# A change to a kernel

A Trainium2 kernel in raw Bass. Each change is traced through the code before it is run; then its result is given, and at the end why.

## The inputs

From the reference program:

~~~python
D_MODEL = 1024
BATCH = 1
SEQ = 512
DEPTH = 1
GRID_W = 64
N_MEM = 256
D_HYENA = 512
HYENA_GROUPS = 8
HYENA_ORDER = 2
SHORT_CONV = 3
FILTER_BANDS = 16
FILTER_EMB = 1 + 2 * FILTER_BANDS
FILTER_FF = 64
DECAY_TARGET = 1e-2
FAST_DECAY_PCT = 0.3
SLOW_DECAY_PCT = 1.5
N_Q_HEADS = 8
N_KV_HEADS = 2
HEAD_DIM = 64
D_ATTN = N_Q_HEADS * HEAD_DIM
D_KV = N_KV_HEADS * HEAD_DIM
Q_BLOCK = 128
ROPE_THETA = 10000.0
D_MIX = D_HYENA + D_ATTN
D_IN = (HYENA_ORDER + 1) * D_HYENA + D_ATTN + 2 * D_KV
MEM_HEADS = 4
MEM_HEAD_DIM = 128
D_MEM_ATTN = MEM_HEADS * MEM_HEAD_DIM
N_GROUPS = 4
EXPERTS_PER_GROUP = 4
N_EXPERTS = N_GROUPS * EXPERTS_PER_GROUP
TOP_K = 2
D_EXPERT = 512
EPS = 1e-6
kernel_name = 'hybrid_hyena_gqa_hmoe_encoder'
~~~

The reference program's inputs, by name, type and shape:

~~~text
x: float32 [1, 512, 1024]
mem: float32 [1, 256, 1024]
norm_mix: float32 [1, 1024]
w_in: float32 [1, 1024, 2304]
hyena_short_w: float32 [1, 3, 1536]
hyena_short_b: float32 [1, 1536]
filt_w1: float32 [1, 33, 64]
filt_b1: float32 [1, 64]
filt_w2: float32 [1, 64, 64]
filt_b2: float32 [1, 64]
filt_w3: float32 [1, 64, 2048]
filt_sin_freq: float32 [1, 2, 64]
hyena_skip: float32 [1, 2, 512]
attn_q_norm: float32 [1, 64]
attn_k_norm: float32 [1, 64]
out_norm_hyena: float32 [1, 512]
out_norm_attn: float32 [1, 512]
w_out: float32 [1, 1024, 1024]
norm_xattn: float32 [1, 1024]
norm_mem: float32 [1, 1024]
w_q_mem: float32 [1, 1024, 512]
w_k_mem: float32 [1, 1024, 512]
w_v_mem: float32 [1, 1024, 512]
mem_q_norm: float32 [1, 128]
mem_k_norm: float32 [1, 128]
w_o_mem: float32 [1, 512, 1024]
norm_moe: float32 [1, 1024]
w_router_grp: float32 [1, 1024, 4]
b_router_grp: float32 [1, 4]
w_router_exp: float32 [1, 1024, 16]
b_router_exp: float32 [1, 16]
w_gate: float32 [1, 16, 1024, 512]
w_up: float32 [1, 16, 1024, 512]
w_down: float32 [1, 16, 512, 1024]
~~~

## The kernel

This version passes the check below. Parts that the changes do not touch are left out, as marked.

~~~python
from contextlib import ExitStack
import numpy as np
import concourse.bass as bass
from concourse import mybir
F32 = mybir.dt.float32
F32R = mybir.dt.float32r
I32 = mybir.dt.int32
ALU = mybir.AluOpType
ACT = mybir.ActivationFunctionType
AX = mybir.AxisListType
P = 128
T, D = 512, 1024
# ... lines 13 to 15 left out
CH = 512
CT = CH // P
# ... lines 18 to 52 left out
def psum_jobs():
# ... lines 54 to 56 left out
    def spec(o, f):
        return [("spec", o, f, c) for c in range(4)]
    jobs += [("mk", j) for j in range(MT)] + [("hT", 0, k) for k in range(KT)] + filt(0, range(4))
    jobs += [("mv", j) for j in range(MT)]
    jobs += spec(0, 0) + filt(1, (0, 1)) + spec(0, 1) + filt(1, (2, 3))
    jobs += [("u", c) for c in range(4)] + [("l1", 0)] + spec(1, 0) + spec(1, 1)
    jobs += [("zT", 0, k) for k in range(4)] + [("u", c) for c in range(4, 8)] + [("l1", 1)]
    for o in range(2):
        jobs += ([("zT", o, k) for k in range(4)] if o else []) + [("fwd", o, f, c) for f in range(2) for c in range(4)]
        jobs += [("u", c) for c in range(8, 12)] if o == 0 else [(key, i) for key in ("q", "kv") for i in range(TT)]
# ... lines 67 to 71 left out
    for s in range(-2, n):
# ... lines 73 to 78 left out
        if s in HR_STEPS:
            jobs += [("hr", HR_STEPS.index(s))]
# ... lines 81 to 95 left out
def build(nc, a, out, xn_dram, y_dram):
    with ExitStack() as ctx:
        base = nc.sbuf_base + (-nc.sbuf_base) % 64
        used = []
        def at(name, kb, shape, dt=F32):
            return nc.alloc_sbuf_tensor_at(name, shape, dt, offset=base + int(kb * KB))
        fence = ctx.enter_context(nc.sbuf_tensor("fence", [P, 205 * 256], F32))
        w_raw = [at(f"w_raw{s}", 4 * s, [P, 1024]) for s in range(NSLOT)]
        w_lo = [at(f"w_lo{s}", 4 * s, [P, 1024], F32R) for s in range(NSLOT)]
        w_hi = [at(f"w_hi{s}", 12 + 4 * s, [P, 1024], F32R) for s in range(NSLOT)]
        sum_diff1 = at("sum_diff1", 24, [P, 2, 4, CH])
        qkv = at("qkv", 24, [P, TT, 768])
        rope_tmp = at("rope_tmp", 36, [P, 640])
        mk = at("mk", 40, [P, MT, 512])
        mv = at("mv", 44, [P, MT, 512])
        hT_hi = at("hT_hi", 48, [P, KT, T], F32R)
        hT_lo = at("hT_lo", 64, [P, KT, T], F32R)
        hT = at("hT", 48, [P, KT, T])
        memT_hi = at("memT_hi", 80, [P, KT, NM], F32R)
        memT_lo = at("memT_lo", 88, [P, KT, NM], F32R)
        w3 = [at("w3_sum", 96, [P, 2, CH]), at("w3_diff", 100, [P, 2, CH])]
        x_in = at("x_in", 120, [P, TT, D])
        mem_raw = at("mem_raw", 136, [P, MT, D])
        w1 = at("w1", 144, [FB, FF])
        w2 = at("w2", 144.5, [FF, FF])
        zemb = at("zemb", 146, [FB, T])
        a1 = at("a1", 148, [FF, T])
        a2 = at("a2", 150, [P, T])
        u = at("u", 80, [P, 12, T])
        dft = at("dft", 104, [P, 2, 4, HALF])
        idft = at("idft", 112, [P, 2, 4, HALF])
        spec = at("spec", 120, [P, 2, 2, 4, CH])
        decay = at("decay", 152, [P, 4, CH])
        zt = at("zt", 152, [P, 4, CH])
        q_sq = at("q_sq", 152, [P, TT, 512])
        ep = at("ep", 160, [P, 4, CH])
        mlp_arg = at("mlp_arg", 172, [FF, T])
        mlp_k = at("mlp_k", 174, [FF, T])
        l1sum = [at("l1sum0", 168, [P, CH]), at("l1sum1", 170, [P, CH])]
        fabs = [at("fabs0", 172, [P, 2, CH]), at("fabs1", 140, [P, 2, CH])]
        ab = at("ab", 168, [P, 4, CH])
# ... lines 137 to 143 stand in the diff
        kT = at("kT", 88, [P, NKV, 2, T], F32R)
        v_hi = at("v_hi", 192, [P, TT, NKV * HD], F32R)
        v_lo = at("v_lo", 194, [P, TT, NKV * HD], F32R)
        mkT = at("mkT", 168, [P, MH, NM])
        x2 = at("x2", 120, [P, TT, D])
        yT_hi = at("yT_hi", 136, [P, KT, T], F32R)
        yT_lo = at("yT_lo", 64, [P, KT, T], F32R)
        att = at("att", 152, [P, TT, 512])
        pr = at("pr", 48, [P, NPR, T])
        pT_hi = at("pT_hi", 56, [P, NPR, T], F32R)
        pT_lo = at("pT_lo", 72, [P, NPR, T], F32R)
        att_sq = at("att_sq", 172, [P, 512])
        inv_wide = at("inv_wide", 176, [P, TT, CT, 2, HD])
        o_sq = at("o_sq", 184, [P, TT, 512])
        y_sq = at("y_sq", 176, [P, CT, CH])
        xn = at("xn", 80, [P, TT, D])
        mq = at("mq", 152, [P, TT, 512])
        mqT = at("mqT", 160, [P, MH, T])
        mpT = at("mpT", 176, [P, MH, MT, T])
        moT_hi = at("moT_hi", 104, [P, MH, T], F32R)
        moT_lo = at("moT_lo", 112, [P, MH, T], F32R)
        slot = [at(f"slot{s}", 16 * s, [P, 4096]) for s in range(6)]
        e_hi = [at(f"e_hi{j}", 96 + 4 * j, [P, 1024], F32R) for j in range(NHI)]
        e_lo = [at(f"e_lo{s}", 16 * s, [P, 4096], F32R) for s in range(6)]
        hg = [at(f"hg{q}", 136 + 4 * q, [P, D]) for q in range(2)]
        hgT_hi = at("hgT_hi", 144, [P, KT * P], F32R)
        hgT_lo = at("hgT_lo", 148, [P, KT * P], F32R)
        sg = at("sg", 152, [P, FE])
        ga = at("ga", 154, [P, FE])
        gaT_hi = at("gaT_hi", 156, [P, FE], F32R)
        gaT_lo = at("gaT_lo", 158, [P, FE], F32R)
        eo = [at(f"eo{q}", 160 + 4 * q, [P, D]) for q in range(2)]
        g_moe = at("g_moe", 168, [P, D])
# ... lines 177 to 196 left out
        def sem(name):
            return ctx.enter_context(nc.semaphore(name))
        jobs = psum_jobs()
        number, place, uses = {}, {}, [0] * 8
        turn, first_s = 0, jobs.index(("S", 0))
        last_s = max(n for n, j in enumerate(jobs) if j[0] == "PT")
        for n, j in enumerate(jobs):
            if j[0] == "O":
                b = 6 + j[1] % 2
            else:
                number[j] = len(number)
                span = 6 if first_s <= n <= last_s else 8
                b, turn = turn % span, (turn + 1) % span
            place[j] = (b, uses[b])
            uses[b] += 1
        filled = sem("psum_filled")
        freed = [sem(f"bank{b}_freed") for b in range(8)]
        def bank(job):
            return banks[place[job][0]]
        def wait_filled(eng, job):
            eng.wait_ge(filled, number[job] + 1)
        def free(ins, job):
            ins.then_inc(freed[place[job][0]], 1)
        def wait_freed(eng, job):
            eng.wait_ge(freed[place[job][0]], place[job][1] + 1)
        def open_bank(pe, job):
            b, use = place[job]
            if use:
                pe.wait_ge(freed[b], use)
        ld = {k: sem(f"ld_{k}") for k in ("x", "mem", "cols", "rows", "rope", "ident", "mats", "iota", "w12", "w3", "zemb", "decay",
                                          "dft", "idft", "x2", "g_moe", "wr")}
        ld_back = [sem(f"rows_back{i}") for i in range(TT)]
        ring_ld = [sem(f"ring_ld{s}") for s in range(NSLOT)]
        s_wh = sem("weight_hi_ready")
        s_wl = sem("weight_lo_ready")
        ring_used = sem("ring_used")
        s_hi = sem("hi_ready")
        s_xn = sem("xn_ready")
        s_arg = sem("mlp_arg_ready")
        s_sin = sem("mlp_sin_done")
# ... lines 237 to 247 stand in the diff
        s_rms = sem("rms_ready")
        s_ms = sem("head_sums_ready")
        s_hrms = sem("head_rms_ready")
        s_abs = sem("filt_abs_ready")
        s_rope = sem("rope_ready")
        s_qhi = sem("q_hi_ready")
        s_qlo = sem("q_lo_ready")
        s_khi = sem("k_hi_ready")
        s_klo = sem("k_lo_ready")
        s_vhi = sem("v_hi_ready")
        s_vlo = sem("v_lo_ready")
        s_phi = sem("probs_hi_ready")
        s_hrec = sem("hyena_inverse_ready")
        s_hwide = sem("hyena_inverse_wide")
        s_qinv = sem("qk_norms_ready")
        s_mkn = sem("mk_normed")
        s_ysq = sem("y_square_ready")
        s_qsq = sem("q_square_ready")
        s_max = sem("score_max_ready")
        s_exp = sem("exp_done")
        s_att = sem("att_normed")
        s_yh = sem("y_hyena_ready")
        s_mqn = sem("mq_normed")
        s_mnorm = sem("mem_probs_ready")
        s_gq = sem("gq_scaled")
        s_asq = sem("probs_used")
        s_osq = sem("out_square_ready")
        s_store = sem("xn_stored")
        s_r1 = sem("route_group_logits")
        s_r2 = sem("route_group_exp")
        s_r3 = sem("route_expert_diff")
        s_r4 = sem("route_expert_exp")
        s_oh = sem("onehots_ready")
# ... lines 281 to 402 left out
            sp_.wait_ge(s_tab, 1)
            nb = sp_.value_load(e_tab[0:1, 31:32], min_val=0, max_val=MAXB - NE) + NE
            def expert_load(b, q, c):
                e = sp_.value_load(e_tab[0:1, bass.ds(b, 1)], min_val=0, max_val=NE - 1)
                sp_.wait_ge(s_used, (count(b - 2, 3), count(b - 2, 7), count(b - 1, 11))[c])
                sp_.sem_inc(waited_sp, 1)
                s = 3 * q + c
                sp_.dma_start(slot_view(s), views[c][:, bass.ds(e, 1)].rearrange("p e t n -> p (e t) n"))\
                    .then_inc(w_ld[s], 16)
            for b, q, c in ((2, 0, 0), (2, 0, 1), (3, 1, 0), (3, 1, 1), (2, 0, 2)):
                expert_load(b, q, c)
            with sp_.Fori(4, nb, 2) as b:
                for q in range(2):
                    expert_load(b + q, q, 0)
                    expert_load(b + q, q, 1)
                    expert_load(b + q - 1, 1 - q, 2)
            expert_load(nb - 1, 1, 2)
            sp_.wait_ge(s_used, count(nb, 3))
            sp_.sem_inc(waited_sp, 1)
            for q in range(2):
                sp_.wait_ge(s_sc[q], nb * 8)
            for i in range(TT):
                for r in range(2):
                    sp_.dma_start(y_back[:, r, i, :], y_dram[r * T + i * P:r * T + (i + 1) * P, :])\
                        .then_inc(ld_back[i], 16)
            for i in range(TT):
                sp_.wait_ge(s_fin, 2 * (i + 1))
                sp_.dma_start(out[0, i * P:(i + 1) * P, :], x2[:, i, :]).then_inc(s_out, 16)
            sp_.wait_ge(s_out, 16 * TT)
        @block.gpsimd
        def _(pool):
            steps = [0]
            def link(ins):
# ... lines 436 to 468 stand in the diff
            for i in range(TT):
                pool.wait_ge(s_xn, TT + 3 + i + 1)
                pool.dma_start(xn_dram[i * P:(i + 1) * P, :], xn[:, i, :]).then_inc(s_store, 16)
            pool.wait_ge(s_rec, 1)
            pool.wait_ge(s_store, 16 * TT)
            pool.wait_ge(s_tab, 1)
            def meta(b, q):
                if not isinstance(b, int) or b >= 2:
                    pool.wait_ge(s_oa, b - 1)
                    pool.wait_ge(s_sc[q], (b - q) * 8)
                pool.tensor_copy(meta_i[:, q, 0:1], rec_sb[:, bass.ds(b, 1), 1:2].rearrange("p b c -> p (b c)"))
                pool.tensor_copy(meta_g[:, q, :], rec_sb[:, bass.ds(b, 1), 2:3].rearrange("p b c -> p (b c)"))\
                    .then_inc(s_meta, 1)
            def gather(b, q):
                if not isinstance(b, int) or b >= 2:
                    pool.wait_ge(s_t, 2 * b - 2)
                pool.tensor_copy(gather_i[:, q, :], rec_sb[:, bass.ds(b, 1), 0:1].rearrange("p b c -> p (b c)"))\
                    .then_inc(s_gi, 1)
                pool.wait_ge(s_gi, b + 1)
                pool.sem_inc(waited_pool, 1)
                pool.indirect_dma_start(hg[q][:], None, xn_dram,
                                        bass.IndirectOffsetOnAxis(ap=gather_i[:, q, :], axis=0)).then_inc(s_gath[q], 16)
            def scatter(b, q):
                pool.wait_ge(s_oa, b + 1)
                pool.wait_ge(s_meta, b + 1)
                if not isinstance(b, int) or b >= 1:
                    pool.wait_ge(s_sc[1 - q], (b + q) * 8)
                pool.sem_inc(waited_pool, 1)
                pool.indirect_dma_start(y_dram, bass.IndirectOffsetOnAxis(ap=meta_i[:, q, 0:1], axis=0),
                                        eo[q][:], None).then_inc(s_sc[q], 16)
            gather(0, 0)
            gather(1, 1)
# ... lines 501 to 507 left out
                meta(b, 0)
                gather(b + 2, 0)
                scatter(b - 1, 1)
                meta(b + 1, 1)
                gather(b + 3, 1)
                scatter(b, 0)
            scatter(nb - 1, 1)
            for q in range(2):
                pool.wait_ge(s_gath[q], (nb + 2) * 8)
        @block.scalar
        def _(act):
            steps = [0]
            def link(ins):
                steps[0] += 1
                ins.then_inc(achain, 1)
                act.wait_ge(achain, steps[0])
            def sine(j, dst):
                act.wait_ge(s_arg, j + 1)
                act.activation(dst[:], mlp_arg[:], ACT.Sin).then_inc(s_sin, 1)
            fb_flat = at("junk", 192, [P, D])[:]
            eps = small[:, 395:396]
            def rms(src, first, n, count):
                for i in range(n):
                    act.activation(fb_flat, src[:, i, :], ACT.Square, accum_out=small[:, first + i:first + i + 1])\
                        .then_inc(s_sq, 1)
                    act.wait_ge(s_sq, count - n + i + 1)
                act.activation(small[:, 16 + first:16 + first + n], small[:, first:first + n], ACT.Sqrt,
                               bias=eps, scale=1.0 / D).then_inc(s_rms, 1)
            act.wait_ge(ld["cols"], 16)
            link(act.activation(eps, col("token"), ACT.Copy, scale=0.0, bias=EPS))
            def abs_pair(o, t):
                wait_freed(act, ("filt", o, t, 0))
                wait_freed(act, ("filt", o, t, 1))
# ... lines 541 to 553 stand in the diff
                               scale=1.0 / width).then_inc(s_hrms, 1)
            def weight_hi(lo, n):
                for m in range(lo, lo + n):
                    act.wait_ge(ring_ld[m % NSLOT], 16 * (m // NSLOT + 1))
                    if m >= NSLOT:
                        wait_used(act, m - NSLOT)
                    act.activation(w_hi[m % NSLOT][:], w_raw[m % NSLOT][:], ACT.Copy).then_inc(s_wh, 1)
            def split_hi(job, dst, scale=1.0):
                wait_filled(act, job)
                act.activation(dst, bank(job)[:], ACT.Copy, scale=scale).then_inc(s_hi, 1)
            def centre_tap(lo):
                for c in range(lo, lo + 4):
                    job = ("u", c)
                    wait_filled(act, job)
                    act.activation(u[:, c, :].rearrange("p (two m) -> p two m", two=2),
                                   bank(job)[:].rearrange("p (m two) -> p two m", two=2), ACT.Identity,
                                   bias=col("short_b", c), scale=col("short_w", 12 + c)).then_inc(s_conv, 1)
            def evac(key, n, dst, scale=None):
                for j in range(n):
                    wait_filled(act, (key, j))
                    out_ = dst(j)
                    by = 1.0 if scale is None else small[:, scale + j:scale + j + 1]
                    free(act.activation(out_, bank((key, j))[:, 0:out_.shape[1]], ACT.Copy, scale=by), (key, j))
            def evac_z(o):
                for k in range(4):
                    job = ("zT", o, k)
                    wait_filled(act, job)
                    if o == 0 and k == 0:
                        wait_freed(act, ("filt", 1, 3, 1))
# ... lines 583 to 599 stand in the diff
                for c in range(2):
                    k = 2 * j + c
                    ins = act.activation(memT_hi[:, k, :], bank(job)[:, c * NM:(c + 1) * NM], ACT.Copy, scale=col("norm_mem", k))
                ins.then_inc(s_hi, 1)
            sine(0, a1)
            weight_hi(0, 3)
            act.wait_ge(ld["x"], 16 * TT)
            rms(x_in, 4, TT, TT)
            act.wait_ge(ld["mem"], 16)
            rms(mem_raw, 0, MT, TT + MT)
            act.wait_ge(s_arg, 2)
            act.activation(a2[0:FF, :], mlp_arg[:], ACT.Sin)
            act.activation(a2[FF:P, 1:T], mlp_arg[:, 1:T], ACT.Sin).then_inc(s_sin, 1)
            act.wait_ge(ld["w3"], 48)
            act.activation(w3[1][FF:P, :, :], w3[0][FF:P, :, :], ACT.Copy, scale=-1.0).then_inc(s_w3, 1)
            weight_hi(3, 1)
            for k in range(4):
                split_hi(("hT", 0, k), hT_hi[:, k, :], col("norm_mix", k))
            act.wait_ge(s_xn, TT + 1)
            evac("mk", MT, lambda j: mk[:, j, :], 16)
            for k in range(4, KT):
                split_hi(("hT", 0, k), hT_hi[:, k, :], col("norm_mix", k))
            weight_hi(4, 3)
            abs_pair(0, 0)
            abs_pair(0, 1)
            weight_hi(7, 1)
            abs_pair(0, 2)
# ... lines 627 to 643 stand in the diff
            act.wait_ge(ld["rows"], 16)
            act.activation(row("gq"), row("gq"), ACT.Copy, scale=HD ** -0.5).then_inc(s_gq, 1)
# ... lines 646 to 657 stand in the diff
                job = ("q", i)
                wait_filled(act, job)
                if i == 0:
                    wait_filled(act, ("fwd", 1, 1, 3))
                act.activation(q_sq[:, i, :], bank(job)[:], ACT.Square).then_inc(s_qsq, 1)
                free(act.activation(qkv[:, i, 0:512], bank(job)[:], ACT.Copy), job)
            weight_hi(26, 1)
            evac("kv", TT, lambda i: qkv[:, i, 512:768])
            weight_hi(27, 1)
            act.wait_ge(s_ab, 4)
            for i in range(TT):
                wait_freed(act, ("kv", i))
            act.activation(v_hi[:], qkv[:, :, 640:768], ACT.Copy).then_inc(s_vhi, 1)
            def q_split_hi(i, roped_count):
                act.wait_ge(s_rope, roped_count)
                act.activation(q_split[:, i, :, 0, :], qkv[:, i, 0:512].rearrange("p (h d) -> p h d", d=HD), ACT.Copy)\
                    .then_inc(s_qhi, 1)
            q_split_hi(0, 1)
            q_split_hi(1, 2)
            head_rms(230, TT * NKV, HD, 2)
            q_split_hi(2, 3)
            head_rms(240, TT * NQ, HD, 3)
            act.wait_ge(s_rope, 4)
            for w in (0, 2):
                ins = act.activation(k_split[:, :, :, w, :], qkv[:, :, 512:640].rearrange("p i (g d) -> p i g d", d=HD), ACT.Copy)
            ins.then_inc(s_khi, 1)
            q_split_hi(3, 5)
            weight_hi(28, 1)
            for j in range(2):
                wait_filled(act, ("mkT", j))
                free(act.activation(mkT[:, 2 * j:2 * j + 2, :].rearrange("p h m -> p (h m)"), bank(("mkT", j))[:], ACT.Copy),
                     ("mkT", j))
            for c in range(CT):
                act.wait_ge(s_z, CT + c + 1)
                act.activation(y_sq[:, c, :], u[:, c, :], ACT.Square).then_inc(s_ysq, 1)
            for h in range(NQ):
                wait_filled(act, ("qT", h))
                free(act.activation(qT[:, h, :], bank(("qT", h))[:], ACT.Copy), ("qT", h))
            for j in range(2 * NKV):
                wait_filled(act, ("kT", j))
                free(act.activation(kT[:, j // 2, j % 2, :], bank(("kT", j))[:], ACT.Copy), ("kT", j))
            job = ("hn",)
            wait_filled(act, job)
            free(act.activation(small[:, 280:312], bank(job)[:, 0:32], ACT.Sqrt, bias=eps, scale=1.0 / HD), job)
            def gqa_exp(s):
# ... lines 703 to 706 left out
                free(act.activation(pr[:, s % NPR, :], bank(("S", s))[:], ACT.Exp, bias=small[:, 100 + s:101 + s],
                                    scale=small[:, c0:c0 + 1],
                                    accum_out=small[:, 140 + s:141 + s]), ("S", s))
            def gqa_pt_hi(s):
# ... lines 711 to 713 left out
                act.activation(pT_hi[:, s % NPR, :], bank(("PT", s))[:], ACT.Copy).then_inc(s_phi, 1)
            def out_square(i):
# ... lines 716 to 718 left out
                free(act.activation(att[:, i, :], bank(job)[:], ACT.Copy), job)
# ... lines 720 to 749 left out
            for h in range(MH):
                wait_filled(act, ("mqT", h))
                free(act.activation(mqT[:, h, :], bank(("mqT", h))[:], ACT.Copy, scale=col("gmq")), ("mqT", h))
            head_rms(40, TT * MH, MHD, 5)
            act.wait_ge(s_mqn, 1)
            def mem_exp(s):
# ... lines 756 to 764 left out
                free(ins, ("MS", s))
            def mem_pt(s):
# ... lines 767 to 769 left out
                free(act.activation(mpT[:, 2 * hp:2 * hp + 2, :, i * P:(i + 1) * P],
                                    bank(job)[:].rearrange("p (h t n) -> p h t n", h=2, t=MT), ACT.Copy), job)
# ... lines 772 to 780 left out
            for k in range(0, KT, 2):
                wait_filled(act, ("hT", 2, k))
                free(act.activation(hT[:, k, :], bank(("hT", 2, k))[:], ACT.Copy, scale=col("norm_moe", k)), ("hT", 2, k))
# ... lines 784 to 788 left out
            def hi_part(b, slot_, part, j):
                if not isinstance(b, int) or count(b, j) > NHI:
                    act.wait_ge(s_used, count(b, j) - NHI)
                act.activation(e_hi[buffer(b, j)][:], slot[slot_][:, 1024 * part:1024 * (part + 1)], ACT.Copy).then_inc(s_ehi, 1)
# ... lines 793 to 798 left out
            def rows_hi(b):
                act.wait_ge(s_t, 2 * b + 2)
                for half in range(2):
                    ins = act.activation(hgT_hi[:, 512 * half:512 * (half + 1)], banks[half][:], ACT.Copy)
# ... lines 803 to 808 left out
            def actT_hi(b):
                act.wait_ge(s_at, b + 1)
                act.activation(gaT_hi[:], banks[4][:], ACT.Copy).then_inc(s_ahi, 1)
            def out_evac(b, q, used):
                act.wait_ge(s_used, used)
                act.wait_ge(s_meta, b + 1)
                act.activation(eo[q][:, 0:512], banks[5][:], ACT.Copy, scale=meta_g[:, q, :])
                act.activation(eo[q][:, 512:D], banks[6][:], ACT.Copy, scale=meta_g[:, q, :]).then_inc(s_oa, 1)
# ... lines 817 to 847 left out
        def _(dve):
            steps = [0]
            def link(ins):
                steps[0] += 1
                ins.then_inc(dchain, 1)
                dve.wait_ge(dchain, steps[0])
            def range_reduce(j):
# ... lines 855 to 861 left out
                link(dve.tensor_scalar(mlp_k[:], mlp_k[:], 12582912.0, None, ALU.subtract))
# ... lines 863 to 868 left out
            def weight_lo(lo, n):
                for m in range(lo, lo + n):
                    dve.wait_ge(s_wh, m + 1)
                    slot_ = m % NSLOT
                    dve.tensor_tensor(w_lo[slot_][:], w_raw[slot_][:], w_hi[slot_][:].bitcast(F32), ALU.subtract)\
                        .then_inc(s_wl, 1)
            def split_lo(job, dst, hi, scale):
                dve.wait_ge(s_hi, splits.index(job) + 1)
                free(dve.scalar_tensor_tensor(dst, bank(job)[:], scale, hi.bitcast(F32), ALU.mult, ALU.subtract), job)
            range_reduce(0)
            dve.wait_ge(s_arg, 1)
            free(dve.tensor_copy(small[0:1, 399:400], cols[0:1, 0:1]), ("mlp", 0))
            for j in range(KT // 2):
                job = ("memT", j)
                dve.wait_ge(s_hi, splits.index(job) + 1)
                for c in range(2):
                    k = 2 * j + c
                    ins = dve.scalar_tensor_tensor(memT_lo[:, k, :], bank(job)[:, c * NM:(c + 1) * NM], col("norm_mem", k),
                                                   memT_hi[:, k, :].bitcast(F32), ALU.mult, ALU.subtract)
                free(ins, job)
# ... lines 889 to 891 left out
            link(dve.reciprocal(small[:, 20:24], small[:, 20:24]))
            for i in range(TT):
                dve.tensor_scalar(x_in[:, i, :], x_in[:, i, :], small[:, 20 + i:21 + i], None, ALU.mult).then_inc(s_xn, 1)
            dve.wait_ge(s_rms, 2)
            dve.reciprocal(small[:, 16:18], small[:, 16:18]).then_inc(s_xn, 1)
            dve.wait_ge(s_arg, 2)
            free(dve.tensor_copy(small[0:1, 399:400], cols[0:1, 0:1]), ("mlp", 1))
            weight_lo(3, 1)
            for k in range(KT):
                split_lo(("hT", 0, k), hT_lo[:, k, :], hT_hi[:, k, :], col("norm_mix", k))
            weight_lo(4, 3)
            dve.wait_ge(ld["decay"], 16)
            def filters(o, t):
                for part_ in range(2):
                    job = ("filt", o, t, part_)
                    wait_filled(dve, job)
                    free(dve.tensor_tensor(sum_diff[o][:, part_, t, :], bank(job)[:], decay[:, t, :], ALU.mult), job)
            def l1_add(o, t):
                dve.wait_ge(s_abs, 4 * o + t + 1)
                plus, minus = fabs[t % 2][:, 0, :], fabs[t % 2][:, 1, :]
                if t == 0:
                    dve.tensor_tensor(l1sum[o][:], plus, minus, ALU.max).then_inc(s_l1, 1)
                else:
                    link(dve.tensor_tensor(plus, plus, minus, ALU.max))
                    dve.tensor_tensor(l1sum[o][:], l1sum[o][:], plus, ALU.add).then_inc(s_l1, 1)
                dve.wait_ge(s_l1, 4 * o + t + 1)
            def l1_norm(o):
                job = ("l1", o)
                wait_filled(dve, job)
                at_ = slice(60 + CT * o, 60 + CT * (o + 1))
                free(dve.tensor_scalar(small[:, at_], bank(job)[:, 0:2 * CT:2], EPS, None, ALU.add), job)
                wait_freed(dve, job)
                c0 = COLS["skip"] + CT * o
# ... lines 925 to 930 stand in the diff
                    dve.wait_ge(s_conv, c + 1)
                    pe_, po = bank(job)[:, 0::2], bank(job)[:, 1::2]
                    ue, uo = u[:, c, 0:HALF], u[:, c, HALF:T]
                    w_prev, w_next = col("short_w", c), col("short_w", 24 + c)
                    dve.scalar_tensor_tensor(ue, po, w_next, ue, ALU.mult, ALU.add)
                    link(dve.scalar_tensor_tensor(uo, pe_, w_prev, uo, ALU.mult, ALU.add))
                    dve.scalar_tensor_tensor(ue[:, 1:HALF], po[:, 0:HALF - 1], w_prev, ue[:, 1:HALF], ALU.mult, ALU.add)
                    free(dve.scalar_tensor_tensor(uo[:, 0:HALF - 1], pe_[:, 1:HALF], w_next, uo[:, 0:HALF - 1],
                                                  ALU.mult, ALU.add), job)
            for t in range(4):
                filters(0, t)
            weight_lo(7, 1)
            l1_add(0, 0)
            l1_add(0, 1)
# ... lines 945 to 953 stand in the diff
            filters(1, 3)
            l1_add(1, 2)
            l1_add(1, 3)
            weight_lo(12, 2)
# ... lines 958 to 963 stand in the diff
                return dve.tensor_reduce(ss, sq3, AX.X, ALU.add)
            for j in range(MT):
                wait_freed(dve, ("mk", j))
                ins = head_sums(mk[:, j, :].rearrange("p (h d) -> p h d", d=MHD),
                                rope_tmp[:, 0:512].rearrange("p (h d) -> p h d", d=MHD), small[:, 40 + MH * j:44 + MH * j])
                if j < MT - 1:
                    link(ins)
            ins.then_inc(s_ms, 1)
            outer_taps(4)
# ... lines 973 to 1005 stand in the diff
                    wait_filled(dve, job)
                    n = CT * o + c
                    free(dve.scalar_tensor_tensor(u[:, c, :], u[:, c, :], small[:, 72 + n:73 + n], bank(job)[:],
                                                  ALU.mult, ALU.add), job)
                    wait_freed(dve, job)
                    dve.scalar_tensor_tensor(u[:, c, :], u[:, c, :], small[:, 60 + n:61 + n], u[:, CT * (o + 1) + c, :],
                                             ALU.mult, ALU.mult).then_inc(s_z, 1)
            def qk(i):
                return qkv[:, i, 0:640].rearrange("p (h d) -> p h d", d=HD)
            def roped(i, keys_done):
                x3 = qk(i)[:, 0:NQ, :]
                t3 = rope_tmp[:, 0:NQ * HD].rearrange("p (h d) -> p h d", d=HD)
                link(dve.tensor_tensor(x3, x3, row("gq").unsqueeze(1).to_broadcast([P, NQ, HD]), ALU.mult))
                x5 = qkv[:, i, 0:NQ * HD].rearrange("p (h s w d) -> p h s w d", s=2, w=2, d=HD // 4)
                t5 = rope_tmp[:, 0:NQ * HD].rearrange("p (h s w d) -> p h s w d", s=2, w=2, d=HD // 4)
                sn = rope[:, 1, i, :].rearrange("p (s w d) -> p s w d", s=2, w=2)
                for w in range(2):
                    for s in range(2):
                        ins = dve.tensor_tensor(t5[:, :, s, w, :], x5[:, :, s, 1 - w, :],
                                                sn[:, s, w, :].unsqueeze(1).to_broadcast([P, NQ, HD // 4]), ALU.mult)
                link(ins)
                link(dve.tensor_tensor(x3, x3, rope[:, 0, i, :].unsqueeze(1).to_broadcast([P, NQ, HD]), ALU.mult))
                dve.tensor_tensor(x3, x3, t3, ALU.add).then_inc(s_rope, 1)
                dve.wait_ge(s_rope, i + 1 + keys_done)
            pointwise(0, 0)
            weight_lo(19, 1)
            pointwise(0, 1)
            weight_lo(20, 2)
            outer_taps(8)
            gated(0)
            weight_lo(22, 1)
            pointwise(1, 0)
# ... lines 1038 to 1085 left out
            def q_split_lo(i):
                dve.wait_ge(s_qhi, i + 1)
                dve.tensor_tensor(q_split[:, i, :, 1, :], qkv[:, i, 0:512].rearrange("p (h d) -> p h d", d=HD),
                                  q_split[:, i, :, 0, :].bitcast(F32), ALU.subtract).then_inc(s_qlo, 1)
# ... lines 1090 to 1099 left out
            dve.tensor_tensor(k_split[:, :, :, 1, :], qkv[:, :, 512:640].rearrange("p i (g d) -> p i g d", d=HD),
                              k_split[:, :, :, 0, :].bitcast(F32), ALU.subtract).then_inc(s_klo, 1)
            q_split_lo(3)
            dve.wait_ge(s_vhi, 1)
            dve.tensor_tensor(v_lo[:], qkv[:, :, 640:768], v_hi[:].bitcast(F32), ALU.subtract).then_inc(s_vlo, 1)
# ... lines 1105 to 1111 left out
            def hyena_norm(c):
                job = ("hr", c)
                wait_filled(dve, job)
                free(dve.scalar_tensor_tensor(u[:, c, :], u[:, c, :], col("hyena_norm", c), bank(job)[:], ALU.mult, ALU.mult), job)
# ... lines 1116 to 1120 left out
                dve.tensor_tensor(pairs(yT_lo[:, c, :]), in_time, pairs(yT_hi[:, c, :].bitcast(F32)), ALU.subtract)\
# ... lines 1122 to 1128 left out
            def gqa_lo(s):
                job = ("PT", s)
                dve.wait_ge(s_phi, s + 1)
                free(dve.tensor_tensor(pT_lo[:, s % NPR, :], bank(job)[:], pT_hi[:, s % NPR, :].bitcast(F32), ALU.subtract), job)
# ... lines 1133 to 1139 left out
            for s in range(NSEQ):
# ... lines 1141 to 1147 left out
                if s - 2 in HR_STEPS:
                    hyena_norm(HR_STEPS.index(s - 2))
# ... lines 1150 to 1161 left out
            def residual(jobkey, h):
                for i in range(TT):
# ... lines 1164 to 1166 left out
                    free(dve.tensor_tensor(xs, xs, bank(job)[:], ALU.add), job)
# ... lines 1168 to 1218 left out
            for k in range(1, KT, 2):
                job = ("hT", 2, k)
                wait_filled(dve, job)
                free(dve.tensor_scalar(hT[:, k, :], bank(job)[:], col("norm_moe", k), None, ALU.mult), job)
# ... lines 1223 to 1241 left out
            free(ins, job)
# ... lines 1243 to 1245 left out
            dve.tensor_tensor(R3(84, 4), gl, bc(R(80, 4), 4), ALU.subtract).then_inc(s_r1, 1)
            first4 = row("first4").unsqueeze(1).to_broadcast([P, TT, 4])
            def first_only(dst, x, top, scratch, scratch1):
                link(dve.tensor_tensor(dst, x, bc(top, 4), ALU.is_equal))
                link(dve.tensor_tensor(scratch, dst, first4, ALU.mult))
                link(dve.tensor_reduce(scratch1, scratch, AX.X, ALU.max))
                link(dve.tensor_tensor(dst, scratch, bc(scratch1, 4), ALU.is_equal))
# ... lines 1253 to 1267 left out
            dve.tensor_tensor(R(200, 4), R(180, 4), R(176, 4), ALU.subtract).then_inc(s_r3, 1)
# ... lines 1269 to 1296 left out
            free(dve.tensor_copy(rt[:, 1500:1628], bank(job)[:, 0:128]), job)
# ... lines 1298 to 1307 left out
            def above(dst, x, bounds, op, scratch):
                link(dve.tensor_scalar(dst, x, float(bounds[0]), None, op))
                for v in bounds[1:]:
                    link(dve.scalar_tensor_tensor(dst, x, float(v), dst, op, ALU.add))
# ... lines 1312 to 1324 left out
            link(dve.tensor_tensor(R(1060, 16), inc, ov, ALU.subtract))
            link(dve.tensor_tensor(R(1060, 16), R(1060, 16), row("expert"), ALU.subtract))
# ... lines 1327 to 1339 left out
            link(dve.tensor_tensor(vals[:, :, 1], vals[:, :, 1], places, ALU.subtract))
# ... lines 1341 to 1363 left out
            free(dve.tensor_copy(rec_sb[:, 0:MAXB, 0:3], bank(job)[:, 0:3 * MAXB].rearrange("p (c b) -> p b c", c=3)), job)
            wait_freed(dve, job)
            dve.tensor_scalar(rec_sb[:, :, 1], rec_sb[:, :, 1], col("spare"), None, ALU.add).then_inc(s_rec, 1)
            def lo_part(b, slot_, part, j):
                dve.wait_ge(s_ehi, count(b, j))
                at_ = slice(1024 * part, 1024 * (part + 1))
                dve.tensor_tensor(e_lo[slot_][:, at_], slot[slot_][:, at_], e_hi[buffer(b, j)][:].bitcast(F32), ALU.subtract)\
# ... lines 1371 to 1375 left out
            def rows_lo(b):
                dve.wait_ge(s_rhi, b + 1)
                for half in range(2):
                    at_ = slice(512 * half, 512 * (half + 1))
                    ins = dve.tensor_tensor(hgT_lo[:, at_], banks[half][:], hgT_hi[:, at_].bitcast(F32), ALU.subtract)
# ... lines 1381 to 1387 left out
            def actT_lo(b):
                dve.wait_ge(s_ahi, b + 1)
                dve.tensor_tensor(gaT_lo[:], banks[4][:], gaT_hi[:].bitcast(F32), ALU.subtract).then_inc(s_alo, 1)
# ... lines 1391 to 1420 left out
        def _(pe):
            def done(ins):
                ins.then_inc(filled, 1)
            def accumulate(job, dst, pairs):
                for n, (l, r) in enumerate(pairs):
                    ins = pe.matmul(dst, l, r, start=(n == 0), stop=(n == len(pairs) - 1))
# ... lines 1427 to 1446 left out
            def residual_done(key):
                def ready(k):
                    if k % (KT // 2) == 0:
                        for i in range(TT):
                            wait_freed(pe, (key, 2 * k // KT, i))
# ... lines 1452 to 1492 left out
            def spec_jobs(o, f):
                for c in range(4):
                    job = ("spec", o, f, c)
# ... lines 1496 to 1538 left out
            def fwd_jobs(o):
                for f in range(2):
                    for c in range(4):
                        job = ("fwd", o, f, c)
# ... lines 1543 to 1549 left out
            def inv_jobs(o):
                pe.wait_ge(s_ab, 2 * o + 2)
# ... lines 1552 to 1621 left out
            for s in range(-2, NSEQ):
# ... lines 1623 to 1626 left out
                if s in HR_STEPS:
                    hyena_inverse_T(HR_STEPS.index(s))
# ... lines 1629 to 1706 left out
            def three(dst, act_hi, act_lo, w_hi_, w_lo_, first, last):
                pe.matmul(dst, act_hi, w_hi_, start=first, stop=False)
                pe.matmul(dst, act_hi, w_lo_, start=False, stop=False)
                return pe.matmul(dst, act_lo, w_hi_, start=False, stop=last)
# ... lines 1711 to 1758 left out
def _constants():
# ... lines 1760 to 1783 left out
    deltas = np.abs(np.linspace(np.log(1e-2) / 1.5, np.log(1e-2) / 0.3, CH, dtype=f32))
    decay = np.exp((-tl[:, None] * deltas[None, :]).astype(f32).astype(np.float64))[parity].reshape(4, P, CH).transpose(1, 0, 2)
# ... lines 1786 to 1841 left out
~~~

## The check

Each version is built for the chip and then run in the instruction-level simulator with its race detector on. The run must end, and the outputs must be finite and agree with the reference within bounds. A version can fail by a data race, a semaphore race, a deadlock, NaN or inf, wrong values, a read of memory that it has not written, or a refusal by the build. The simulator fills memory that was never written with NaN and refuses most reads of bytes that still belong to an earlier tile.

## Change 1, to the kernel above

~~~diff
--- before.py
+++ after.py
@@ -137,7 +137,7 @@
         sum_diff0 = at("sum_diff0", 176, [P, 2, 4, CH])
         sum_diff = [sum_diff0, sum_diff1]
         sd = at("sd", 176, [P, 2, 4, CH])
-        tmp = at("tmp", 192, [P, 2, CH])
+        odd = at("odd", 192, [P, 2, CH])
         q_split = at("q_split", 136, [P, TT, NQ, 2, HD], F32R)
         k_split = at("k_split", 160, [P, TT, NKV, 3, HD], F32R)
         qT = at("qT", 104, [P, NQ, T], F32R)
@@ -237,11 +237,7 @@
         s_l1 = sem("l1_added")
         s_skip = sem("skip_scaled")
         s_w3 = sem("filter_weights_ready")
-        s_kab = sem("spec_ready")
         s_conv = sem("conv_ready")
-        s_a = sem("fwd_sum_ready")
-        s_b = sem("fwd_diff_ready")
-        s_pb = sem("prod_b_ready")
         s_ab = sem("prod_used")
         s_z = sem("z_ready")
         s_sq = sem("square_done")
@@ -436,33 +432,7 @@
                 steps[0] += 1
                 ins.then_inc(pchain, 1)
                 pool.wait_ge(pchain, steps[0])
-            def spec_parts(o, f):
-                for c in range(4):
-                    wait_freed(pool, ("spec", o, f, c))
-                for c in range(2):
-                    pool.tensor_tensor(spec[:, o, f, c, :], ep[:, c, :], ep[:, 2 + c, :], ALU.add)
-                    last = pool.tensor_tensor(spec[:, o, f, 2 + c, :], ep[:, c, :], ep[:, 2 + c, :], ALU.subtract)
-                last.then_inc(s_kab, 1)
             pool.memset(a2[FF:P, 0:1], 0.0).then_inc(s_w3, 1)
-            for o in range(2):
-                for f in range(2):
-                    spec_parts(o, f)
-            for o in range(2):
-                for f in range(2):
-                    n = 2 * o + f
-                    for c in range(4):
-                        wait_freed(pool, ("fwd", o, f, c))
-                    if n:
-                        pool.wait_ge(s_ab, n)
-                    pool.tensor_tensor(ab[:, 0, :], ep[:, 0, :], ep[:, 2, :], ALU.add)
-                    pool.tensor_tensor(ab[:, 1, :], ep[:, 1, :], ep[:, 3, :], ALU.add).then_inc(s_a, 1)
-                    pool.wait_ge(s_a, n + 1)
-                    pool.wait_ge(s_b, n + 1)
-                    kre, kim = spec[:, o, f, 2, :], spec[:, o, f, 3, :]
-                    pool.tensor_tensor(ep[:, 1, :], ab[:, 2, :], kre, ALU.mult)
-                    pool.tensor_tensor(ep[:, 3, :], ab[:, 3, :], kim, ALU.mult)
-                    pool.tensor_tensor(tmp[:, 0, :], ab[:, 2, :], kim, ALU.mult)
-                    pool.tensor_tensor(tmp[:, 1, :], ab[:, 3, :], kre, ALU.mult).then_inc(s_pb, 1)
             pool.wait_ge(s_hrec, 1)
             pool.tensor_copy(inv_wide[:].rearrange("p t c w d -> p (t c w) d"),
                              small[:, 280:312].unsqueeze(2).to_broadcast([P, 8 * TT, HD])).then_inc(s_hwide, 1)
@@ -541,13 +511,16 @@
                 if 4 * o + t >= 2:
                     act.wait_ge(s_l1, 4 * o + t - 1)
                 act.activation(fabs[t % 2][:], sum_diff[o][:, :, t, :], ACT.Abs).then_inc(s_abs, 1)
-            def evac_spec(o, f):
-                if 2 * o + f:
-                    act.wait_ge(s_kab, 2 * o + f)
-                for c in range(4):
-                    job = ("spec", o, f, c)
+            transforms = [("spec", 0, 0), ("spec", 0, 1), ("spec", 1, 0), ("spec", 1, 1),
+                          ("fwd", 0, 0), ("fwd", 0, 1), ("fwd", 1, 0), ("fwd", 1, 1)]
+            def evac_odd(key):
+                n = transforms.index(key)
+                if n:
+                    wait_freed(act, transforms[n - 1] + (1,))
+                for c in range(2):
+                    job = key + (2 + c,)
                     wait_filled(act, job)
-                    free(act.activation(ep[:, c, :], bank(job)[:], ACT.Copy), job)
+                    free(act.activation(odd[:, c, :], bank(job)[:], ACT.Copy), job)
             def head_rms(first, n, width, count, floor=None):
                 act.wait_ge(s_ms, count)
                 act.activation(small[:, first:first + n], small[:, first:first + n], ACT.Sqrt, bias=eps if floor is None else floor,
@@ -583,17 +556,6 @@
                     if o == 1 and k == 0:
                         wait_filled(act, ("fwd", 0, 1, 3))
                     free(act.activation(zt[:, k, :], bank(job)[:], ACT.Copy), job)
-            def evac_fwd(o):
-                for f in range(2):
-                    for c in range(4):
-                        job = ("fwd", o, f, c)
-                        wait_filled(act, job)
-                        if c == 0:
-                            if o == 0 and f == 0:
-                                act.wait_ge(s_kab, 4)
-                            else:
-                                act.wait_ge(s_ab, 2 * o + f)
-                        free(act.activation(ep[:, c, :], bank(job)[:], ACT.Copy), job)
             for j in range(KT // 2):
                 job = ("memT", j)
                 wait_filled(act, job)
@@ -627,17 +589,17 @@
             abs_pair(0, 3)
             evac("mv", MT, lambda j: mv[:, j, :], 16)
             weight_hi(8, 3)
-            evac_spec(0, 0)
+            evac_odd(("spec", 0, 0))
             abs_pair(1, 0)
             abs_pair(1, 1)
-            evac_spec(0, 1)
+            evac_odd(("spec", 0, 1))
             abs_pair(1, 2)
             weight_hi(11, 1)
             abs_pair(1, 3)
             weight_hi(12, 2)
             centre_tap(0)
-            evac_spec(1, 0)
-            evac_spec(1, 1)
+            evac_odd(("spec", 1, 0))
+            evac_odd(("spec", 1, 1))
             weight_hi(14, 1)
             evac_z(0)
             weight_hi(15, 2)
@@ -646,12 +608,14 @@
             weight_hi(17, 1)
             centre_tap(4)
             weight_hi(18, 1)
-            evac_fwd(0)
+            evac_odd(("fwd", 0, 0))
+            evac_odd(("fwd", 0, 1))
             weight_hi(19, 3)
             centre_tap(8)
             weight_hi(22, 1)
             evac_z(1)
-            evac_fwd(1)
+            evac_odd(("fwd", 1, 0))
+            evac_odd(("fwd", 1, 1))
             head_rms(40, MT * MH, MHD, 1)
             weight_hi(23, 3)
             for i in range(TT):
@@ -925,6 +889,16 @@
                 dve.tensor_tensor(small[:, 72 + CT * o:72 + CT * (o + 1)], small[:, at_], cols[:, c0:c0 + CT], ALU.mult)\
                     .then_inc(s_skip, 1)
                 link(dve.reciprocal(small[:, at_], small[:, at_]))
+            def sums_and_differences(job, dst):
+                for c in range(2):
+                    wait_filled(dve, job(c))
+                    wait_freed(dve, job(2 + c))
+                    even, odd_ = bank(job(c))[:], odd[:, c, :]
+                    dve.tensor_tensor(dst(c), even, odd_, ALU.add)
+                    free(dve.tensor_tensor(dst(2 + c), even, odd_, ALU.subtract), job(c))
+                wait_freed(dve, job(1))
+            def spec_sums(o, f):
+                sums_and_differences(lambda c: ("spec", o, f, c), lambda c: spec[:, o, f, c, :])
             def outer_taps(lo):
                 for c in range(lo, lo + 4):
                     job = ("u", c)
@@ -945,9 +919,11 @@
             weight_lo(8, 3)
             l1_add(0, 2)
             l1_add(0, 3)
+            spec_sums(0, 0)
             filters(1, 0)
             filters(1, 1)
             l1_add(1, 0)
+            spec_sums(0, 1)
             filters(1, 2)
             l1_add(1, 1)
             weight_lo(11, 1)
@@ -958,6 +934,8 @@
             outer_taps(0)
             l1_norm(0)
             weight_lo(14, 1)
+            spec_sums(1, 0)
+            spec_sums(1, 1)
             weight_lo(15, 3)
             def head_sums(x3, sq3, ss):
                 link(dve.tensor_tensor(sq3, x3, x3, ALU.mult))
@@ -973,33 +951,28 @@
             l1_norm(1)
             weight_lo(18, 1)
             def pointwise(o, f):
-                n = 2 * o + f
-                for c in range(4):
-                    wait_freed(dve, ("fwd", o, f, c))
-                if n == 0:
-                    dve.wait_ge(s_kab, 4)
                 if o == 1 and f == 0:
                     wait_filled(dve, ("inv", 0, CT - 1))
-                dve.tensor_tensor(ab[:, 2, :], ep[:, 0, :], ep[:, 2, :], ALU.subtract)
-                dve.tensor_tensor(ab[:, 3, :], ep[:, 1, :], ep[:, 3, :], ALU.subtract).then_inc(s_b, 1)
-                dve.wait_ge(s_a, n + 1)
-                kre, kim = spec[:, o, f, 0, :], spec[:, o, f, 1, :]
-                are, aim = ab[:, 0, :], ab[:, 1, :]
+                sums_and_differences(lambda c: ("fwd", o, f, c), lambda c: ab[:, c, :])
                 s_ = sd[:, f]
-                dve.wait_ge(s_b, n + 1)
-                dve.tensor_tensor(s_[:, 0, :], are, kre, ALU.mult)
-                dve.tensor_tensor(s_[:, 1, :], aim, kim, ALU.mult)
-                dve.tensor_tensor(s_[:, 2, :], are, kim, ALU.mult)
-                link(dve.tensor_tensor(s_[:, 3, :], aim, kre, ALU.mult))
-                dve.tensor_tensor(ep[:, 0, :], s_[:, 0, :], s_[:, 1, :], ALU.subtract)
-                link(dve.tensor_tensor(ep[:, 2, :], s_[:, 2, :], s_[:, 3, :], ALU.add))
-                dve.wait_ge(s_pb, n + 1)
-                dve.tensor_tensor(ab[:, 0, :], ep[:, 1, :], ep[:, 3, :], ALU.subtract)
-                link(dve.tensor_tensor(ab[:, 1, :], tmp[:, 0, :], tmp[:, 1, :], ALU.add))
-                dve.tensor_tensor(s_[:, 0, :], ep[:, 0, :], ab[:, 0, :], ALU.add)
-                dve.tensor_tensor(s_[:, 2, :], ep[:, 0, :], ab[:, 0, :], ALU.subtract)
-                dve.tensor_tensor(s_[:, 1, :], ep[:, 2, :], ab[:, 1, :], ALU.add)
-                dve.tensor_tensor(s_[:, 3, :], ep[:, 2, :], ab[:, 1, :], ALU.subtract).then_inc(s_ab, 1)
+                k1re, k1im, k2re, k2im = (spec[:, o, f, n, :] for n in range(4))
+                are, aim, bre, bim = (ab[:, n, :] for n in range(4))
+                dve.tensor_tensor(s_[:, 0, :], are, k1re, ALU.mult)
+                dve.tensor_tensor(s_[:, 1, :], aim, k1im, ALU.mult)
+                dve.tensor_tensor(s_[:, 2, :], are, k1im, ALU.mult)
+                dve.tensor_tensor(s_[:, 3, :], aim, k1re, ALU.mult)
+                dve.tensor_tensor(ep[:, 0, :], bre, k2re, ALU.mult)
+                dve.tensor_tensor(ep[:, 1, :], bim, k2im, ALU.mult)
+                dve.tensor_tensor(ep[:, 2, :], bre, k2im, ALU.mult)
+                link(dve.tensor_tensor(ep[:, 3, :], bim, k2re, ALU.mult))
+                dve.tensor_tensor(ab[:, 0, :], s_[:, 0, :], s_[:, 1, :], ALU.subtract)
+                dve.tensor_tensor(ab[:, 1, :], s_[:, 2, :], s_[:, 3, :], ALU.add)
+                dve.tensor_tensor(ab[:, 2, :], ep[:, 0, :], ep[:, 1, :], ALU.subtract)
+                link(dve.tensor_tensor(ab[:, 3, :], ep[:, 2, :], ep[:, 3, :], ALU.add))
+                for n in range(2):
+                    dve.tensor_tensor(s_[:, n, :], ab[:, n, :], ab[:, 2 + n, :], ALU.add)
+                    ins = dve.tensor_tensor(s_[:, 2 + n, :], ab[:, n, :], ab[:, 2 + n, :], ALU.subtract)
+                ins.then_inc(s_ab, 1)
             def gated(o):
                 for c in range(CT):
                     job = ("inv", o, c)
~~~

### Trace

1. The diff, hunk by hunk.
- `tmp` becomes `odd`, at 192 KB, `[P, 2, CH]` F32 (4 KB).
- Semaphores `s_kab`, `s_a`, `s_b` and `s_pb` go; `s_ab` stays.
- Pool loses `spec_parts` and its half of the pointwise work.
- ACT: `evac_spec` becomes `evac_odd`, which copies jobs 2 and 3 of a transform into `odd`.
- `evac_fwd` goes, with its `s_kab` and `s_ab` waits.
- ACT call sites now use `evac_odd` for four spec and four fwd transforms.
- DVE gains `sums_and_differences` and `spec_sums`, which read the even banks and `odd`.
- DVE call sites: `spec_sums(0,0)` before `filters(1,0)`, `spec_sums(0,1)` before `filters(1,2)`, `spec_sums(1,0)` and `(1,1)` between `weight_lo(14, 1)` and `weight_lo(15, 3)`.
- `pointwise` now works wholly on DVE, over `ab`, `sd`, `ep` and `spec`.

2. Bytes of `odd`, 192 to 196 KB. In the printed lines the address is shared with `junk`, `v_hi` and `v_lo`. `junk` is written by ACT in `rms`, and each Square is followed by `act.wait_ge(s_sq, ...)`. The first `odd` write comes much later on ACT. `v_hi` is written after `act.wait_ge(s_ab, 4)`, and `s_ab` reaches 4 after the last DVE read of `odd`. `v_lo` follows `s_vhi`. All of these users are ordered.

3. Operands. `dve.tensor_tensor(dst(c), even, odd_, ALU.add)` has one PSUM input and one SBUF input, with an F32 output in SBUF. The Trainium skill's PSUM page allows VectorE at most one tensor input from PSUM, so this is legal. Both start at partition 0.

4. Does the new writer of `spec` meet live data? `spec` covers 120 to 152 KB, 8 KB for each (o, f). (0,0) and (0,1) land on `x_in`, whose transposes precede the awaited `filled` count. (1,0) is 136 to 144 KB and includes `fabs1` at 140. DVE has passed `l1_add(1, 3)` before `spec_sums(1, 0)`, and that read `fabs[1]` after `s_abs` reached 8. ACT has no later abs. (1,1) lies on `w1` to `a2`, which the mlp and filter jobs used, and those are filled before spec(1,1). No overlap with live data remains.

5. `odd` reuse, first trip. For (spec,0,0) `n` is 0, so there is no wait. ACT waits for filled of job 2, copies to `odd[0]`, frees it, then does the same with job 3 into `odd[1]`. DVE waits `wait_freed(dve, job(2 + c))` before each read. For (spec,0,1), `n` is 1 and ACT executes `wait_freed(act, ("spec", 0, 0, 1))`. That bank is freed by the DVE subtract of c = 1, after both `odd` halves were read on DVE's FIFO queue. The handshake orders the data, but it also makes ACT wait for DVE, so the two program orders have to be compared.

6. Orders around (0,0) and (0,1). ACT: abs(0,3), mv, weight_hi(8,3), odd(0,0), abs(1,0), abs(1,1), odd(0,1), abs(1,2), weight_hi(11,1), abs(1,3), weight_hi(12,2).
DVE: weight_lo(8,3), l1_add(0,2), l1_add(0,3), sums(0,0), filters(1,0), filters(1,1), l1_add(1,0), sums(0,1), filters(1,2), l1_add(1,1), weight_lo(11,1), filters(1,3), l1_add(1,2), l1_add(1,3), weight_lo(12,2).
- abs(1,0) needs filters(1,0) and `s_l1` at 3: both are available.
- abs(1,1) needs filters(1,1) and `s_l1` at 4: available.
- l1_add(1,0) needs `s_abs` at 5, from abs(1,0), which precedes odd(0,1).
- odd(0,1) needs sums(0,0), done earlier.
- abs(1,2) needs filters(1,2) and `s_l1` at 5. These come after sums(0,1), whose inputs are ready.
- weight_lo(11,1) needs `s_wh` at 12, behind abs(1,2).
- abs(1,3) needs filters(1,3) and `s_l1` at 6, which DVE gives.
No cycle occurs in this stretch.

7. Orders around (1,0) and (1,1). ACT, from the hunk: `weight_hi(12, 2)`, `centre_tap(0)`, `evac_odd(("spec", 1, 0))`, `evac_odd(("spec", 1, 1))`, `weight_hi(14, 1)`, `evac_z(0)`.
DVE: `outer_taps(0)`, `l1_norm(0)`, `weight_lo(14, 1)`, `spec_sums(1, 0)`, `spec_sums(1, 1)`, `weight_lo(15, 3)`.
Can each proceed?
- centre_tap(0) and outer_taps(0) run on u jobs 0 to 3, and l1_norm(0) on the l1 job.
- ACT in odd(1,0) has `n` = 2 and waits for freed of (spec,0,1,1), already given. It copies jobs 2 and 3.
- ACT in odd(1,1) has `n` = 3 and executes `wait_freed(act, ("spec", 1, 0, 1))`. The only free of that job is the subtract inside `spec_sums(1, 0)`.
- DVE reaches `weight_lo(14, 1)` first, which executes `dve.wait_ge(s_wh, m + 1)` with m = 14, so it needs `s_wh` at 15.

8. Count of `s_wh` on ACT before odd(1,1): weight_hi(0,3) gives 3, (3,1) 4, (4,3) 7, (7,1) 8, (8,3) 11, (11,1) 12, (12,2) 14. The fifteenth increment belongs to `weight_hi(14, 1)`, printed right after `evac_odd(("spec", 1, 1))`. Thus DVE holds at `s_wh` >= 15 with the value 14, and ACT holds at the freed count that DVE would give two calls later. Could another increment meet ACT's wait? `freed[b]` counts frees of one bank, and the next use of that bank is opened only after this one is freed, by `open_bank`. No other increment arrives. The old `evac_spec` waited on `s_kab` from Pool, a third queue that did not pass through `weight_lo(14, 1)`, so this dependency on DVE is new.

9. Remaining places. `pointwise` writes `ep` and `ab` after `link`ed steps. The third phase overwrites `ab[0..3]` after a link that follows all products. In the fwd part, odd(0,1) waits on pointwise(0,0), which DVE reaches before `weight_lo(19, 1)`, and ACT's weight_hi(18,1) is already past. That part closes, though it is never reached.

10. Forecast. Data orders around `odd`, `spec` and `ab` look closed. The wait cycle between ACT's odd(1,1) and DVE's weight_lo(14,1) does not depend on the schedule, because both are in-order queues with fixed programs. The run is expected to stop there, with both engines waiting and PE, Pool and SP stalling behind them.

Verdict before the run: it deadlocks (chance of passing: 2 in 100).

### Result

The version deadlocked.

~~~text
DeadlockException: Deadlock detected!
simulate(): machine quiescent with 39 timeline(s) still parked — deadlock:
  core 0 I-2000: parked on SemWait { wait: SyncWait { sync_type: semaphore, id: 133, ant_name: Some("weight_hi_ready"), wait_mode: sem_ge_imm, wait_value: Some(15), wait_reg: None }, receive_overhead_ns: 7 }
  core 0 I-219: parked on SemWait { wait: SyncWait { sync_type: semaphore, id: 135, ant_name: Some("ring_used"), wait_mode: sem_ge_imm, wait_value: Some(10), wait_reg: None }, receive_overhead_ns: 0 }
  core 0 I-3671: parked on SemWait { wait: SyncWait { sync_type: semaphore, id: 108, ant_name: Some("bank7_freed"), wait_mode: sem_ge_imm, wait_value: Some(6), wait_reg: None }, receive_overhead_ns: 29 }
~~~

## Trying a fix

Step 8 found this cycle. I-2000 is DVE's `weight_lo(14, 1)`, needing `weight_hi_ready` at 15 while ACT's count is 14. A repair must free `("spec", 1, 0, 1)` before that wait; placing both `spec_sums` calls first also matches ACT's order.

~~~diff
--- before.py
+++ after.py
@@ -934,7 +934,7 @@
             outer_taps(0)
             l1_norm(0)
-            weight_lo(14, 1)
             spec_sums(1, 0)
             spec_sums(1, 1)
+            weight_lo(14, 1)
             weight_lo(15, 3)
             def head_sums(x3, sq3, ss):
~~~

`spec_sums(1, 0)` now frees the bank that lets ACT copy the (1, 1) halves and reach `weight_hi(14, 1)`; DVE asks for the fifteenth increment only afterwards. No count or address changes. The fwd transforms also close on the printed lines, because `pointwise(0, 0)` precedes `weight_lo(19, 1)`. The remaining risk is a race or a second cycle in the left-out DVE lines around `pointwise(1, 1)`, which the first run never reached; that risk looks modest. Chance of passing: 87 in 100.

The patched version failed with a data race.

~~~text
RaceCondition: Single-core race (core 0)
WRITE(ab_91) without proper synchronization with prior op READ(ab_91) which is DVE instruction #161, but this WRITE is only synchronized with DVE instructions through #159.
Prior Instruction I-2090 : DVE TensorTensor out=[dt.float32@sd_93_set+1024:[[4096, 128], [1, 512]]] in=[dt.float32@ab_91_set:[[2048, 128], [1, 512]], dt.float32@ab_91_set+1024:[[2048, 128], [1, 512]]] op=AluOpType.subtract 
Current Instruction I-2097 : DVE TensorTensor wait:S[bank6_freed]>=9 out=[dt.float32@ab_91_set:[[2048, 128], [1, 512]]] in=[dt.float32@bank4_set:[[512, 128], [1, 512]], dt.float32@odd_94_set:[[1024, 128], [1, 512]]] op=AluOpType.add 
~~~

### A second try, on top of the first

The first fault is gone: the run passed both spec transforms and reached `pointwise(0, 1)`, where a race that the deadlock hid now shows. READ #161, I-2090, is the `n` = 0 subtract at the end of `pointwise(0, 0)`, which reads `ab[:, 0, :]` and `ab[:, 2, :]`. The last `link` covers only #159, the add into `ab[:, 3, :]`. WRITE I-2097, waiting for `bank6_freed` at 9 from ACT's copy of ("fwd", 0, 1, 2), is the first add of the next `sums_and_differences` into `ab[:, 0, :]`. The change dropped the old waits on DVE's own counts and put this write there. DVE can wait for its last `s_ab` increment. Waiting at the end of `pointwise` covers all four reads and every later call.

~~~diff
--- before.py
+++ after.py
@@ -974,4 +974,5 @@
                     ins = dve.tensor_tensor(s_[:, 2 + n, :], ab[:, n, :], ab[:, 2 + n, :], ALU.subtract)
                 ins.then_inc(s_ab, 1)
+                dve.wait_ge(s_ab, 2 * o + f + 1)
             def gated(o):
                 for c in range(CT):
~~~

The waits ask for 1, 2, 3 and 4, each supplied by the DVE subtract just before, so no cycle can arise. They order the final `ab` reads and `sd` writes before the next pass; the other `ab`, `ep` and `spec` reuses already stand behind a `link` or `wait_freed`. The risk left is in later code that once relied on Pool's handshakes, or in left-out lines near `pointwise(1, 1)`. Chance of passing: 87 in 100.

The patched version passed the check.

The run confirms that both faults are gone and that nothing behind them stops the simulator; the patched version was not run on a chip. The patch cures both and keeps the move off Pool. The reorder holds `weight_lo(14, 1)` behind both `spec_sums` calls. The first try's "A repair must free" is too strong: `weight_hi(14, 1)` put before `evac_odd(("spec", 1, 1))` on ACT would break this cycle too. Its guess that the remaining risk lay in left-out lines was also wrong, since the race stood in the printed lines of `pointwise(0, 0)` and `pointwise(0, 1)`. The wait after `pointwise(1, 1)` was not tested alone.

## Why change 1 failed

The rule that decides the deadlock comes from the code: a wait holds everything later in its engine's program. The kernel before the change contained the same `weight_lo(14, 1)`, but Pool combined the spectra and raised `s_kab`, so ACT needed nothing from DVE there.

The second fault has its own rule: program order between two DVE instructions does not by itself order a write after an earlier read of the same bytes, and the race detector asks for a wait or an explicit drain that covers the read. The Trainium skill's DVE page shows that the order of a queue is no fence for a read after a write; here the hazard is the reverse one, and its effect on a chip was not run. Before the change, Pool waited on `s_ab` before it wrote `ab[:, 0, :]`, and ACT's `evac_fwd` waited on it before refilling `ep`, which DVE awaited before its own writes.

The hang page of the Trainium skill lists unsatisfiable semaphore waits as a cause of hangs, so a chip would hang on the first fault too.

The trace in hindsight. Steps 7 and 8 decided the first fault.

Step 6 is wrong on "`s_l1` at 5. These come after sums(0,1)": `l1_add(1, 0)` raises it to 5 before `spec_sums(0, 1)`.

Step 8 is wrong on "two calls later": `spec_sums(1, 0)` is the next call after `weight_lo(14, 1)`.

Step 10 is wrong on "Data orders around `odd`, `spec` and `ab` look closed". With the deadlock gone, the detector refused the first write to `ab` in `pointwise(0, 1)`. The same gap makes step 9 wrong on "`pointwise` writes `ep` and `ab` after `link`ed steps": in `pointwise(0, 1)` the first writes to `ab` follow no `link` that covers the last reads in `pointwise(0, 0)`. The patched version closes the gap with `dve.wait_ge(s_ab, 2 * o + f + 1)` at the end of `pointwise`.

To carry over. When work moves from a third engine to one that already exchanges other data with the producer, write both program orders side by side and check each new wait against every older wait ahead of the instruction that satisfies it, counting the increments. Then list what each removed wait ordered, and find what orders it now, even where both accesses are on one engine.
